# Transformer layer: differential attention, gated convolution, convolutional FFN, layer norms

A Trainium2 kernel in Tile, and a series of changes to it. Each change is traced through the code, then its result is given.

The kernel computes one layer on a 1024 by 1024 input. `split` cuts fp32 operands into F32R high and low parts, `mm3` adds three matmuls per product in PSUM, and the query, key, convolution, up and down projections use seven block products in place of eight. Attention heads and gated convolutions are projected in turn, and their 128-row blocks go to the DRAM tiles `cat_d`; `mixer` reloads them and splits them into `ring` tiles (block 3 into `c8`) for the output projection, except that the first half of block 7 is split straight from `ws[3]`. Layer norm, the gated FFN with its own convolution, and the down projection follow. The framework derives the waits from tile accesses, gives slots at first writes in code order per tag, and `after` adds a few ordering edges.

## The inputs

The reference program's inputs, by name, type and shape:

~~~text
x: float32 [1, 1024, 1024]
w_in: float32 [1, 1024, 3072]
lambda_q1: float32 [1, 64]
lambda_k1: float32 [1, 64]
lambda_q2: float32 [1, 64]
lambda_k2: float32 [1, 64]
attn_norm_g: float32 [1, 128]
conv_w: float32 [1, 3, 512]
w_out: float32 [1, 1024, 1024]
ln1_g: float32 [1, 1024]
ln1_b: float32 [1, 1024]
ffn_w_up: float32 [1, 1024, 5632]
ffn_conv_w: float32 [1, 3, 2816]
ffn_conv_b: float32 [1, 2816]
ffn_w_down: float32 [1, 2816, 1024]
ln2_g: float32 [1, 1024]
ln2_b: float32 [1, 1024]
~~~

## The kernel

This version passes the check below.

~~~python
from contextlib import ExitStack
import concourse.bass as bass
import concourse.tile as tile
from concourse import mybir
from concourse.masks import make_identity
from concourse._compat import with_exitstack
F32 = mybir.dt.float32
F32R = mybir.dt.float32r
BF16 = mybir.dt.bfloat16
AF = mybir.ActivationFunctionType
ALU = mybir.AluOpType
AX = mybir.AxisListType
PSUM = bass.MemoryType.PSUM
P = 128
S = 1024
D = 1024
NT = S // P
NK = D // P
H = 4
DH = 64
FF = 2816
NF = FF // P
ALPHA = 2.0 ** 0.25
LAM_INIT = 0.8 - 0.6
EPS = 1e-5
QC = 256
NEG = -1e30
NKEEP = 3
NEARLY = 4
VORDER = (0, 4, 1, 5, 2, 6, 3, 7)
NWARM = 16
FIN = 5
OWED = (0, 1)
NTHIRD = 7
RMS_AT = [(c, 1) for c in range(4)]
K_ORDER = (4, 5, 0, 1, 2, 6, 7, 3)
OPS = ("11", "t1", "t2", "22", "t3", "21", "t4")
@with_exitstack
def layer_kernel(ctx: ExitStack, tc: tile.TileContext, x, xt, w_in, w_v, lam, vecs, w_out, ln, w_up, w_down, out):
    nc = tc.nc
    V, A, T, G = nc.vector, nc.scalar, nc.tensor, nc.gpsimd
    SQ = nc.sync
    def after(late, early):
        tc.add_manual_dep(late.ins, early.ins.name, mybir.DependencyInfo(
            mybir.DependencyClass.NoSync, mybir.DependencyReason.DATA), reason="order")
    def pool(name, stack=None, side=None, space=None, **kw):
        args = dict(name=name, bufs=1, reuse_waits="tile")
        if space is not None:
            args["space"] = space
        if side is not None:
            args["side"] = side
        return (stack or ctx).enter_context(tc.tile_pool(**args))
    def split(hi, lo, src, scale=None, eng=None):
        if scale is None:
            A.copy(hi, src)
            (eng or V).tensor_tensor(lo, src, hi.bitcast(F32), op=ALU.subtract)
        else:
            A.mul(hi, src, scale)
            V.scalar_tensor_tensor(lo, src, scale, hi.bitcast(F32), op0=ALU.mult, op1=ALU.subtract)
    def mm3(ps, lh, ll, rh, rl, first, last, **kw):
        T.matmul(ps, lh, rh, start=first, stop=False, **kw)
        T.matmul(ps, lh, rl, start=False, stop=False, **kw)
        T.matmul(ps, ll, rh, start=False, stop=last, **kw)
    def parts(ring, a, eng=None):
        v = ring.tile([P, 2, 4, P], F32R, name="a", tag="ring", bufs=RING[0])
        split(v[:, 0], v[:, 1], a, eng=eng)
        return v
    def block_product(ring, ps, a, ops, n, first, v=None):
        v = parts(ring, a) if v is None else v
        hi, lo = v[:, 0], v[:, 1]
        bh, bl = ops[n]
        for k in range(4):
            mm3(ps, hi[:, k, :], lo[:, k, :], bh[:, k, :], bl[:, k, :], first and k == 0, k == 3,
                skip_group_check=True)
    RING = [6]
    def flat(v):
        return v[:, :, :].rearrange("p a b -> p (a b)")
    def pair(ring, tp, wa, wb, ops, X, Z, Y, c11=None, c12=None, early=False, eng=V, ready=None, lean=False):
        a11, a12, a21, a22 = wa[:, 0:4, :], wa[:, 4:8, :], wb[:, 0:4, :], wb[:, 4:8, :]
        def tmp(n):
            return tp.tile([P, 4, P], F32, name=n, tag=n)
        if not early:
            block_product(ring, X, a11, ops, "11", True)
            p1 = flat(tmp("p1"))
            A.copy(p1, X)
        v1 = v2 = None
        if ready:
            v1, s2, v2 = ready
            s1 = None
        else:
            s1 = tmp("s1")
            eng.tensor_tensor(s1, a21, a22, op=ALU.add)
        block_product(ring, Z, s1, ops, "t1", True, v1)
        p5 = flat(tmp("p5"))
        A.copy(p5, Z)
        if not ready:
            s2 = s1 if lean else tmp("s2")
            eng.tensor_tensor(s2, s1, a11, op=ALU.subtract)
        block_product(ring, X, s2, ops, "t2", False, v2)
        u2 = flat(tmp("u2"))
        A.copy(u2, X)
        s4 = s2 if lean else tmp("s1")
        eng.tensor_tensor(s4, a12, s2, op=ALU.subtract)
        block_product(ring, Z, s4, ops, "22", False)
        c12 = u2 if c12 is None else c12
        V.tensor_tensor(c12, Z, u2, op=ALU.add)
        s3 = a21 if lean else tmp("s2")
        eng.tensor_tensor(s3, a11, a21, op=ALU.subtract)
        block_product(ring, X, s3, ops, "t3", False)
        V.tensor_tensor(p5, X, p5, op=ALU.add)
        if not early:
            Y = Z if Y is None else Y
            block_product(ring, Y, a12, ops, "21", True)
            c11 = p1 if c11 is None else c11
            V.tensor_tensor(c11, Y, p1, op=ALU.add)
        block_product(ring, X, a22, ops, "t4", False)
        return c11, c12, X, p5
    const = pool("const")
    dram = ctx.enter_context(tc.tile_pool(name="dram", bufs=1, space=bass.MemoryType.DRAM))
    act_d = dram.tile([NF, P, S], F32, name="act_d")
    h1_d = dram.tile([NT, P, D], F32, name="h1_d")
    v_d = dram.tile([2, P, H, NT, P], F32, name="v_d")
    cat_d = [[dram.tile([P, 512], F32, name=f"cat_d{k}_{c}") for c in range(2)] for k in range(8)]
    ident = const.tile([P, P], F32, name="ident")
    make_identity(nc, ident)
    identb = const.tile([P, P], BF16, name="identb")
    G.tensor_copy(identb, ident)
    mhalf = const.tile([P, 1], F32, name="mhalf")
    G.memset(mhalf, -0.5)
    epsc = const.tile([P, 1], F32, name="epsc")
    G.memset(epsc, EPS)
    ones = const.tile([P, P], F32R, name="ones")
    maskb = const.tile([P, P], BF16, name="maskb")
    G.memset(maskb, 0.0)
    G.affine_select(out=maskb, in_=maskb, pattern=[[-1, P]], compare_op=ALU.is_ge, fill=NEG,
                    base=0, channel_multiplier=1)
    G.memset(ones.bitcast(F32), 1.0 / P)
    xop_st, ab = ExitStack(), ExitStack()
    xop = {n: pool(f"xop_{n}", xop_st) for n in OPS}
    wraw = pool("wraw", side="right")
    xb = {n: [xop[n].tile([P, 4, 512], F32R, name=f"xb_{n}{c}", tag=f"xb_{n}{c}") for c in "hl"] for n in OPS}
    p_tr = pool("p_tr", ab, space=PSUM)
    p_pj = pool("p_pj", ab, space=PSUM)
    p_pv = pool("p_pv", ab, space=PSUM)
    st0 = ExitStack()
    ini = pool("ini", st0, side="right")
    p_in = pool("p_in", st0, space=PSUM, side="right")
    xpl = [pool(f"xs{i}", st0, side="right") for i in range(2)]
    xs = {t: xpl[i // 5].tile([P, NK, P], F32, name=f"xt{t}", tag="xt", bufs=(5, 3)[i // 5])
          for i, t in enumerate(VORDER)}
    wv = []
    NRAW = 3
    def load_wv(k0):
        raw = wraw.tile([P, 2, 512], F32, name=f"wv{k0}_r", tag="wr", bufs=NRAW)
        w_ = ini.tile([P, 2, 2, 512], F32R, name=f"wv{k0}_s", tag="wv", bufs=4)
        wv.extend((w_[:, 0, i, :], w_[:, 1, i, :]) for i in range(2))
        parts = ((0, 1), (1, 2)) if k0 == 0 else ((0, 2),)
        def load(i):
            a, b = parts[i]
            SQ.dma_start(raw[:, a:b, :], w_v[:, k0 + a:k0 + b, :])
            split(w_[:, 0, a:b, :], w_[:, 1, a:b, :], raw[:, a:b, :])
        return load
    def put(n, ts, v, eng=None):
        split(xb[n][0][:, :, ts], xb[n][1][:, :, ts], v, eng=eng)
    vparts = {}
    def x_operands(t, halves=(0, 1)):
        vp = vparts.get(t) or [None] * NK
        for i in halves:
            src = xs[t][:, 4 * i:4 * i + 4, :]
            ts = slice(t % 4 * P, (t % 4 + 1) * P)
            n = ("11", "21") if t < 4 else (None, "22")
            if n[i]:
                put(n[i], ts, src)
                vp[4 * i:4 * i + 4] = [[xb[n[i]][c][:, k, ts] for c in range(2)] for k in range(4)]
            else:
                b12 = ini.tile([P, 2, 4, P], F32R, name=f"b12_{t}", tag="b12", bufs=2)
                split(b12[:, 0], b12[:, 1], src)
                vp[4 * i:4 * i + 4] = [[b12[:, c, k, :] for c in range(2)] for k in range(4)]
        vparts[t] = vp
    def x_combine(t):
        ts = slice((t - 4) * P, (t - 3) * P)
        lo_, hi_ = xs[t][:, 0:4, :], xs[t][:, 4:8, :]
        b11, b21 = xs[t - 4][:, 0:4, :], xs[t - 4][:, 4:8, :]
        def tmp(n, a, b):
            v = ini.tile([P, 4, P], F32, name=n, tag=n if n in ("t1", "t2") else "t34", bufs=2)
            V.tensor_tensor(v, a, b, op=ALU.subtract)
            return v
        t1 = tmp("t1", lo_, b11)
        put("t1", ts, t1)
        t2 = tmp("t2", hi_, t1)
        put("t2", ts, t2)
        t3 = tmp("t3", hi_, lo_)
        put("t3", ts, t3)
        t4 = tmp("t4", b21, t2)
        put("t4", ts, t4)
    def v_mm(ps, t, k):
        xh, xl = vparts[t][k]
        mm3(ps, xh, xl, wv[k][0], wv[k][1], k == 0, k == NK - 1)
    def v_out(ps, t):
        vs = ini.tile([P, 2, 512], F32R, name=f"vs{t}", tag="vs", bufs=2)
        split(vs[:, 0, :], vs[:, 1, :], ps)
        for c in range(2):
            SQ.dma_start(v_d[c][:, :, t, :], vs[:, c, :].bitcast(F32).rearrange("p (h d) -> p h d", h=H))
    pv_ = {}
    def bank_of(t):
        pv_[t] = p_in.tile([P, 512], F32, name=f"vps{t}", tag="v", bufs=4)
    def load_x(t, halves=(0, 1)):
        for i in halves:
            SQ.dma_start(xs[t][:, 4 * i:4 * i + 4, :], xt[t][:, 4 * i:4 * i + 4, :])
    wt = p_tr.tile([P, 4, P], F32, name="wt", tag="tr", bufs=1)
    for i in range(NWARM):
        T.transpose(wt[:, i % 4, :], ident, ident)
    for t in (0, 4):
        bank_of(t)
    load0 = load_wv(0)
    load0(0)
    load_x(0, (0,))
    x_operands(0, (0,))
    load0(1)
    load_x(4, (0,))
    x_operands(4, (0,))
    load_wv(2)(0)
    load_x(0, (1,))
    load_x(4, (1,))
    x_operands(0, (1,))
    x_operands(4, (1,))
    load_wv(4)(0)
    load_wv(6)(0)
    for t in VORDER[2:]:
        SQ.dma_start(xs[t], xt[t])
    for k0 in (0, 1, 2, 4, 6):
        for t in (0, 4):
            for k in ((k0,) if k0 < 2 else (k0, k0 + 1)):
                v_mm(pv_[t], t, k)
    for t in (0, 4):
        v_out(pv_[t], t)
    x_operands(VORDER[2])
    for n, t in enumerate(VORDER[2:], 2):
        bank_of(t)
        if n + 1 < NT:
            x_operands(VORDER[n + 1])
        if n % 2 == 0:
            x_combine(VORDER[n - 1])
        elif n == NT - 1:
            x_combine(t)
        for k in range(NK):
            v_mm(pv_[t], t, k)
        v_out(pv_[t], t)
    cols = const.tile([P, vecs.shape[1]], F32, name="cols")
    SQ.dma_start(cols, vecs)
    fcw = lambda j, f: cols[:, j * NF + f:j * NF + f + 1]
    fcb = lambda f: cols[:, 66 + f:67 + f]
    cw = lambda j, c: cols[:, 88 + 4 * j + c:89 + 4 * j + c]
    gm = const.tile([P, 1], F32, name="gm")
    V.tensor_scalar(gm, cols[:, 100:101], -0.5 * (1.0 - LAM_INIT), None, op0=ALU.mult)
    gp = const.tile([P, 1], F32, name="gp")
    V.tensor_scalar(gp, cols[:, 100:101], 1.5 * (1.0 - LAM_INIT), None, op0=ALU.mult)
    lt = ini.tile([P, 4, DH], F32, name="lt")
    SQ.dma_start(lt, lam.rearrange("(o a) d -> o a d", o=1).broadcast_to([P, 4, DH]))
    lp = ini.tile([P, 2, DH], F32, name="lp")
    V.tensor_tensor(lp, lt[:, 0:4:2, :], lt[:, 1:4:2, :], op=ALU.mult)
    ls = const.tile([P, 2], F32, name="ls")
    V.reduce_sum(ls, lp, axis=AX.X)
    le = const.tile([P, 2], F32, name="le")
    A.activation(le, ls, AF.Exp)
    nlam = const.tile([P, 1], F32, name="nlam")
    V.tensor_tensor(nlam, le[:, 1:2], le[:, 0:1], op=ALU.subtract)
    V.tensor_scalar(nlam, nlam, -LAM_INIT, None, op0=ALU.add)
    st0.close()
    p_sc = pool("p_sc", ab, space=PSUM, side="right")
    qk = pool("qk", ab, side="right")
    at = pool("at", ab, side="right")
    wt_ = pool("wtmp", ab, side="right")
    wp = pool("wab", ab, side="right")
    uw = pool("uw", ab, side="right")
    kz = pool("kz", ab, side="right")
    def wpair(f0, f1, src, pl, tags, bufs):
        res = []
        for f, tag, b in zip((f0, f1), tags, bufs):
            w = pl.tile([P, NK, P], F32, name=f"w{f}", tag=tag, bufs=b)
            SQ.dma_start(w, src[f])
            res.append(w)
        return res
    def project(b0, b1, c11=None, c12=None):
        wa, wb = wpair(b0, b1, w_in, wraw, ("wr", "wr"), (NRAW, NRAW))
        X = p_pj.tile([P, 512], F32, name=f"X{b0}", tag="pj", bufs=2)
        Z = p_pj.tile([P, 512], F32, name=f"Z{b0}", tag="pj", bufs=2)
        return pair(wp, wt_, wa, wb, xb, X, Z, None, c11, c12, lean=True)
    RING[0] = 4
    c0, c1 = slice(0, 512), slice(512, 1024)
    klo = []
    for m in range(2):
        kl = kz.tile([P, S], F32R, name=f"klo{m}", tag=f"klo{m}")
        G.memset(kl[(1 - m) * DH:(2 - m) * DH].bitcast(F32), 0.0)
        klo.append(kl)
    rms, post = [], []
    def normalise(h, c, osb):
        sq = at.tile([P, QC], F32, name="sq", tag="sq")
        V.tensor_tensor(sq, osb, osb, op=ALU.mult)
        sqh = at.tile([P, QC], F32R, name="sqh", tag="sqh")
        sql = at.tile([P, QC], F32R, name="sql", tag="sql")
        split(sqh, sql, sq)
        mq = p_pv.tile([P, 512], F32, name="mq", tag="pv", bufs=1)
        T.matmul(mq[:, :QC], ones, sqh, start=True, stop=False)
        T.matmul(mq[:, :QC], ones, sql, start=False, stop=True)
        me = at.tile([P, QC], F32, name="me", tag="sq")
        A.activation(me, mq[:, :QC], AF.Identity, bias=epsc)
        y = at.tile([P, QC], F32, name="y", tag="sql")
        A.activation(y, me, AF.Ln)
        A.activation(y, y, AF.Exp, scale=-0.5)
        G.tensor_tensor(me, me, y, op=ALU.mult)
        G.tensor_tensor(me, me, y, op=ALU.mult)
        G.tensor_scalar(me, me, gm, gp, op0=ALU.mult, op1=ALU.add)
        G.tensor_tensor(y, y, me, op=ALU.mult)
        G.tensor_tensor(osb, y, osb, op=ALU.mult)
        SQ.dma_start(cat_d[h][c // 2][:, c % 2 * QC:(c % 2 + 1) * QC], osb)
    def attention(h):
        q2 = [qk.tile([P, S], F32R, name=f"q{m}_{h}", tag=f"q{m}") for m in range(2)]
        k2 = [qk.tile([P, S], F32R, name=f"k{m}_{h}", tag=f"k{m}") for m in range(2)]
        def put_q(cs, v):
            for m in range(2):
                a_, b_ = slice(m * DH, (m + 1) * DH), slice((1 - m) * DH, (2 - m) * DH)
                A.mul(q2[m][a_, cs], v[a_], DH ** -0.5)
                V.scalar_tensor_tensor(q2[m][b_, cs], v[a_], DH ** -0.5, q2[m][a_, cs].bitcast(F32),
                                       op0=ALU.mult, op1=ALU.subtract)
        def put_k(cs, v):
            for m in range(2):
                a_, b_ = slice(m * DH, (m + 1) * DH), slice((1 - m) * DH, (2 - m) * DH)
                A.copy(k2[m][a_, cs], v[a_])
                A.copy(k2[m][b_, cs], v[a_])
                V.tensor_tensor(klo[m][a_, cs], v[a_], k2[m][a_, cs].bitcast(F32), op=ALU.subtract)
        qa, qb, ka, kb = project(h, H + h)
        put_k(c1, kb)
        put_q(c1, qb)
        put_q(c0, qa)
        put_k(c0, ka)
        vhl = at.tile([P, 2, NT, P], F32R, name=f"vhl{h}", tag="vhl")
        for c in range(2):
            SQ.dma_start(vhl[:, c].bitcast(F32), v_d[c][:, h])
        vh, vl = vhl[:, 0], vhl[:, 1]
        def spread(c, qi, pm, pa):
            i, nkb = 2 * c + qi, 2 * c + 2
            for j0 in range(0, i + 1, 4):
                nj = min(4, i + 1 - j0)
                tp = p_tr.tile([P, 4, P], F32, name="tp", tag="tr", bufs=1)
                for j in range(nj):
                    T.transpose(tp[:, j, :], pm[0][:, (j0 + j) * P:(j0 + j + 1) * P], ident)
                g = pa[j0 // 4]
                split(g[:, 0, 0:nj, qi * P:(qi + 1) * P], g[:, 1, 0:nj, qi * P:(qi + 1) * P], tp[:, :nj, :])
            if qi == 0:
                return
            o = p_pv.tile([P, 512], F32, name="o", tag="pv", bufs=1)
            for j in range(nkb):
                qs = slice(P if j == nkb - 1 else 0, QC)
                mm3(o[:, qs], vh[:, j, :], vl[:, j, :], pa[j // 4][:, 0, j % 4, qs], pa[j // 4][:, 1, j % 4, qs],
                    j == 0, j == nkb - 1, skip_group_check=True)
            osb = at.tile([P, QC], F32, name="osb", tag="osb")
            A.copy(osb, o[:, :QC])
            rms.append(lambda: normalise(h, c, osb))
        for c in range(S // QC):
            nkb = 2 * c + 2
            pa = [at.tile([P, 2, 4, QC], F32R, name=f"pa{h}_{c}_{g}", tag="pa", bufs=2) for g in range((nkb + 3) // 4)]
            for qi in range(2):
                i = 2 * c + qi
                n = (i + 1) * P
                qs = slice(i * P, (i + 1) * P)
                if post:
                    post.pop(0)()
                nm = at.tile([P, 2], F32, name="nm", tag="nm", bufs=3)
                sm = at.tile([P, 2], F32, name="sm", tag="sm", bufs=3)
                pm = []
                for m in range(2):
                    if i >= 4 or m == 0:
                        sc_ = p_sc.tile([P, S], F32, name="sc", tag="sc", bufs=2)
                    sc = sc_[:, m * 512:] if i < 4 else sc_
                    for b0 in range(0, n, 512):
                        b1 = min(n, b0 + 512)
                        bs = slice(b0, max(b1, b0 + 256))
                        T.matmul(sc[:, bs], q2[m][:, qs], k2[m][:, bs], start=True, stop=False)
                        T.matmul(sc[:, bs], q2[m][:, qs], klo[m][:, bs], start=False, stop=b1 < n)
                    T.matmul(sc[:, qs], identb, maskb, start=False, stop=True)
                    V.tensor_reduce(nm[:, m:m + 1], sc[:, :n], axis=AX.X, op=ALU.max, negate=True)
                    if i >= 4 or m == 0:
                        pt_ = at.tile([P, S], F32, name=f"p{m}", tag="p", bufs=3)
                    pt = pt_[:, m * 512:] if i < 4 else pt_
                    A.activation(pt[:, :n], sc[:, :n], AF.Exp, bias=nm[:, m:m + 1], accum_out=sm[:, m:m + 1])
                    pm.append(pt)
                if rms and (c, qi) in RMS_AT:
                    rms.pop(0)()
                rc = at.tile([P, 2], F32, name="rc", tag="rc", bufs=3)
                V.reciprocal(rc, sm)
                cc = at.tile([P, 1], F32, name="cc", tag="cc", bufs=3)
                V.tensor_tensor(cc, rc[:, 1:2], nlam, op=ALU.mult)
                A.mul(pm[0][:, :n], pm[0][:, :n], rc[:, 0:1])
                V.scalar_tensor_tensor(pm[0][:, :n], pm[1][:, :n], cc, pm[0][:, :n],
                                       op0=ALU.mult, op1=ALU.add)
                post.append(lambda c=c, qi=qi, pm=pm, pa=pa: spread(c, qi, pm, pa))
    def convolve(j):
        w = uw.tile([P, S], F32, name=f"w{j}", tag="w")
        u = us[j]
        V.tensor_scalar(w, u[:, 2:S + 2], cw(2, j), None, op0=ALU.mult)
        V.scalar_tensor_tensor(w, u[:, 1:S + 1], cw(1, j), w, op0=ALU.mult, op1=ALU.add)
        V.scalar_tensor_tensor(w, u[:, 0:S], cw(0, j), w, op0=ALU.mult, op1=ALU.add)
        ws[j] = w
    def gate_out(j, halves):
        for cs, v in halves:
            V.tensor_tensor(ws[j][:, cs], v, ws[j][:, cs], op=ALU.mult)
            if j < 3 or cs is c1:
                SQ.dma_start(cat_d[4 + j][cs.start // 512], ws[j][:, cs])
    us, ws = {}, {}
    def new_u(j):
        us[j] = uw.tile([P, S + 2], F32, name=f"u{j}", tag="u")
        G.memset(us[j][:, 0:2], 0.0)
        return us[j][:, 2:514], us[j][:, 514:S + 2]
    def conv_1(j):
        ca, cb, va, vb = project(16 + j, 20 + j, *new_u(j))
        V.tensor_tensor(cb, vb, cb, op=ALU.mult)
        V.tensor_tensor(ca, va, ca, op=ALU.mult)
        convolve(j)
    def conv_2(j):
        ua, ub = new_u(j + 1)
        _, _, ba, bb = project(16 + j + 1, 12 + j, ua, ub)
        gate_out(j, ((c1, bb), (c0, ba)))
    def conv_3(j):
        va, vb, ba, bb = project(20 + j + 1, 12 + j + 1)
        ca, cb = us[j + 1][:, 2:514], us[j + 1][:, 514:S + 2]
        V.tensor_tensor(ca, va, ca, op=ALU.mult)
        V.tensor_tensor(cb, vb, cb, op=ALU.mult)
        convolve(j + 1)
        gate_out(j + 1, ((c0, ba), (c1, bb)))
    fill = [lambda f=f, j=j: f(j) for j in (0, 2) for f in (conv_1, conv_2, conv_3)]
    CONV = (fill[0:1], fill[1:3], fill[3:4], fill[4:6])
    nc.scalar.preload_act_table_set("natural_log_exp_and_others")
    for h in range(H):
        attention(h)
        for step in CONV[h] if h < H - 1 else [post.pop(0)] + CONV[h]:
            step()
        if post:
            post.pop(0)()
    rms.pop(0)()
    xop_st.close()
    RING[0] = 7
    p8_st, hop_st, cp_st, d_st = ExitStack(), ExitStack(), ExitStack(), ExitStack()
    e0 = pool("e0", p8_st)
    cat = {(0, 7): e0.tile([P, 2, 512], F32R, name="c0_7", tag="ring", bufs=RING[0])}
    split(cat[0, 7][:, 0], cat[0, 7][:, 1], ws[3][:, c0])
    ab.close()
    p8 = pool("p8", p8_st, space=PSUM)
    ew = pool("ew", p8_st, side="right")
    late_p = [pool(f"hop{n}", hop_st) for n in range(4)]
    hop = pool("hop", hop_st)
    gp = pool("gp", d_st)
    cc = pool("cc", cp_st, side="right")
    cx = pool("cx", cp_st, side="right")
    cp = pool("cp", cp_st, side="right")
    LATE_OPS = ("t2", "22", "t3", "t4")
    hb = {}
    def wtile(shape, name):
        n = nw[0] % 5
        nw[0] += 1
        if n < NRAW:
            return wraw.tile(shape, F32, name=name, tag="wr", bufs=NRAW)
        return ew.tile(shape, F32, name=name, tag="wg", bufs=5 - NRAW)
    nw = [0]
    def bank(name):
        return p8.tile([P, 512], F32, name=name, tag="b", bufs=8)
    def bcast_row(pl, i, name):
        tl = pl.tile([P, D], F32, name=name, tag=name)
        SQ.dma_start(tl, ln[i:i + 1, :].broadcast_to([P, D]))
        return tl
    def layer_norm(pl, r, dst, gt, bt):
        st = pl.tile([P, 2, 6], F32, name="st", tag="st", bufs=3)
        for i in range(2):
            V.bn_stats(st[:, i, :], r[:, i * 512:(i + 1) * 512])
        mv = pl.tile([P, 2], F32, name="mv", tag="mv", bufs=3)
        V.bn_aggr(mv, st)
        ve = pl.tile([P, 1], F32, name="ve", tag="ve", bufs=3)
        G.tensor_scalar(ve, mv[:, 1:2], EPS, None, op0=ALU.add)
        rs = pl.tile([P, 1], F32, name="rs", tag="rs", bufs=3)
        G.tensor_tensor(rs, ve, mhalf, op=ALU.pow)
        V.scalar_tensor_tensor(r, r, mv[:, 0:1], gt, op0=ALU.subtract, op1=ALU.mult)
        return V.scalar_tensor_tensor(dst, r, rs, bt, op0=ALU.mult, op1=ALU.add)
    def transposed(src, k0):
        ps = p8.tile([P, 4, P], F32, name="trp", tag="b", bufs=8)
        for j in range(4):
            T.transpose(ps[:, j, :], src[:, (k0 + j) * P:(k0 + j + 1) * P], ident)
        return ps
    def put(n, t, v):
        if n not in hb:
            pl = late_p[LATE_OPS.index(n)] if n in LATE_OPS else hop
            hb[n] = [pl.tile([P, 4, 512], F32R, name=f"hb_{n}{c}", tag=f"hb_{n}{c}") for c in "hl"]
        ts = slice(t % 4 * P, (t % 4 + 1) * P)
        split(hb[n][0][:, :, ts], hb[n][1][:, :, ts], v)
    wo = {}
    def weights(i):
        k = K_ORDER[i]
        raw = wtile([P, 2, 512], f"wo{k}_r")
        SQ.dma_start(raw, w_out[k * P:(k + 1) * P, :].rearrange("p (a b) -> p a b", a=2))
        w = late_p[i // 2].tile([P, 4, 512], F32R, name=f"wo{k}", tag=f"hb_{LATE_OPS[i // 2]}{'hl'[i % 2]}")
        split(w[:, 0:2], w[:, 2:4], raw)
        wo[k] = w
    def mixer(i, half):
        k = K_ORDER[i]
        if (half, k) in cat:
            return
        cr = cc.tile([P, 512], F32, name="cr", tag="cr", bufs=4)
        last_load[0] = SQ.dma_start(cr, cat_d[k][half])
        if i < NK - 1:
            c = e0.tile([P, 2, 512], F32R, name=f"c{half}_{k}", tag="ring", bufs=RING[0])
        else:
            c = cx.tile([P, 2, 512], F32R, name=f"c{half}_{k}", tag="c8")
        split(c[:, 0], c[:, 1], cr)
        cat[half, k] = c
    xr, acc, last_norm, last_load = {}, {}, [None], [None]
    def rows(t):
        xr[t] = cx.tile([P, D], F32, name=f"xr{t}", tag="xr", bufs=5)
        d = SQ.dma_start(xr[t], x[t * P:(t + 1) * P, :])
        if t < 2:
            after(d, last_load[0])
    def banks(t):
        acc[t] = [bank(f"op{t}_{d}") for d in range(2)]
    def mms(t, i):
        k = K_ORDER[i]
        c, w, ts = cat[t // 4, k], wo[k], slice(t % 4 * P, (t % 4 + 1) * P)
        for d in range(2):
            mm3(acc[t][d], c[:, 0, ts], c[:, 1, ts], w[:, d], w[:, 2 + d], i == 0, i == NK - 1)
    def norm(t):
        r = xr[t]
        for d in range(2):
            ds_ = slice(d * 512, (d + 1) * 512)
            V.scalar_tensor_tensor(r[:, ds_], r[:, ds_], ALPHA, acc[t][d], op0=ALU.mult, op1=ALU.add)
        last_norm[0] = layer_norm(cp, r, r, g1, b1)
        SQ.dma_start(h1_d[t], r)
    def first_half(t):
        put("11", t, transposed(xr[t], 0))
        put("21", t, transposed(xr[t], 4))
    diff = {}
    def old_rows(t):
        diff[t] = cx.tile([P, 512], F32, name=f"diff{t}", tag="diff", bufs=4)
        SQ.dma_start(diff[t], h1_d[t - 4][:, 0:512])
    def norm_diff(t):
        norm(t)
        V.tensor_tensor(diff[t], xr[t][:, 0:512], diff[t], op=ALU.subtract)
    def second_half(t):
        v = diff[t]
        put("t1", t, transposed(v, 0))
        V.tensor_tensor(v, xr[t][:, 512:D], v, op=ALU.subtract)
    def late(n, t):
        r = xr[t]
        if n == "t2":
            src = diff[t]
        elif n == "22":
            src = r[:, 512:D]
        elif n == "t3":
            src = r[:, 0:512]
            V.tensor_tensor(src, r[:, 512:D], src, op=ALU.subtract)
        else:
            src = cc.tile([P, 512], F32, name=f"b21_{t}", tag="cr", bufs=4)
            SQ.dma_start(src, h1_d[t - 4][:, 512:D])
            V.tensor_tensor(src, src, diff[t], op=ALU.subtract)
        put(n, t, transposed(src, 0))
    early, gates = {}, {}
    def wgate(f):
        w = wtile([P, NK, P], f"w{f}")
        d = SQ.dma_start(w, w_up[f])
        if f in (0, 1, 2, 3, NF):
            after(d, last_load[0])
        return w
    def gate_parts(f):
        w = wgate(f)
        gates[f] = w, parts(e0, w[:, 0:4, :]), parts(e0, w[:, 4:8, :])
    then = {(2, 2): [lambda: norm(1)], (2, 5): [lambda: first_half(0)], (3, 2): [lambda: first_half(1)],
            (3, 6): [lambda: first_half(2)], (4, 5): [lambda: first_half(3)], (7, 4): [lambda: gate_parts(0)],
            (7, 7): [lambda: gate_parts(1)]}
    for i in range(NK):
        then.setdefault((3, i), []).append(lambda i=i: mixer(i, 1))
    for t in range(4, NT - 1):
        then.setdefault((t + 1, 6), []).insert(0, lambda t=t: second_half(t))
    for t in range(2):
        banks(t)
    for i in range(NK):
        weights(i)
        mixer(i, 0)
        if i == 5:
            for t in range(2):
                rows(t)
            g1, b1 = bcast_row(cp, 0, "g1"), bcast_row(cp, 1, "b1")
        for t in range(2):
            mms(t, i)
    for t in range(2, NT):
        banks(t)
        rows(t)
        if t >= 4:
            old_rows(t)
        if t == 2:
            norm(0)
        elif t <= 4:
            norm(t - 1)
        else:
            norm_diff(t - 1)
        for i in range(NK):
            mms(t, i)
            for f in then.get((t, i), ()):
                f()
    def gate_half(f, second):
        if not second:
            X = bank(f"X{f}")
            block_product(e0, X, None, hb, "11", True, gates[f][1])
            p1 = gp.tile([P, 512], F32, name=f"p1_{f}", tag="p1", bufs=1)
            A.copy(p1, X)
            early[f] = [X, p1]
        else:
            X, p1 = early[f]
            Y = bank(f"Y{f}")
            block_product(e0, Y, None, hb, "21", True, gates[f][2])
            c11 = gp.tile([P, 512], F32, name=f"c11_{f}", tag="c11", bufs=NEARLY)
            V.tensor_tensor(c11, Y, p1, op=ALU.add)
            early[f] = gates[f][0], X, c11
    norm_diff(NT - 1)
    gate_half(0, False)
    gate_half(0, True)
    gate_parts(2)
    for t in (4, 5, 6):
        late("t2", t)
    gate_half(1, False)
    second_half(7)
    for t in (4, 5, 6):
        late("22", t)
    late("t2", 7)
    late("22", 7)
    gate_parts(3)
    gate_half(1, True)
    for t in (4, 5):
        late("t3", t)
    gate_half(2, False)
    for t in (6, 7):
        late("t3", t)
    wu0 = wgate(NF)
    s1 = gp.tile([P, 4, P], F32, name="s1_0", tag="s1", bufs=1)
    after(V.tensor_tensor(s1, wu0[:, 0:4, :], wu0[:, 4:8, :], op=ALU.add), last_norm[0])
    v1 = parts(e0, s1)
    gate_half(2, True)
    for t in (4, 5):
        late("t4", t)
    gate_half(3, False)
    for t in (6, 7):
        late("t4", t)
    V.tensor_tensor(s1, s1, early[0][0][:, 0:4, :], op=ALU.subtract)
    ready1 = v1, s1, parts(e0, s1)
    gate_half(3, True)
    cp_st.close()
    e1 = pool("e1", p8_st, side="right")
    dp = pool("dph", d_st)
    HK = NF // 2
    NTAIL, RT = 8, 5
    half1 = [NF - 3, NF - 2] + list(range(HK - 2))
    half2 = list(range(HK - 2, NF - 3)) + [NF - 1]
    def operand(src, which, i, tail=False, eng=None):
        if tail and not (which == "T" and i < HK - NTAIL + RT):
            v = ep.tile([P, 2, 512], F32R, name=f"{which}{i}", tag="ra", bufs=NF - NKEEP)
        else:
            v = e0.tile([P, 2, 512], F32R, name=f"{which}{i}", tag="ring", bufs=RING[0])
        split(v[:, 0, :], v[:, 1, :], src, eng=eng)
        return v
    act, b11, ready = [], [], []
    for f in range(NF):
        if f in early:
            wg, X, c11 = early[f]
        else:
            wg, X, c11 = wgate(f), bank(f"X{f}"), None
        wu = wu0
        if f:
            wu = e1.tile([P, NK, P], F32, name=f"w{NF + f}", tag="wu", bufs=2)
            SQ.dma_start(wu, w_up[NF + f])
        gs = dp.tile([P, S + 2], F32, name=f"gs{f}", tag="gs")
        G.memset(gs[:, 0:2], 0.0)
        if f in early:
            A.copy(gs[:, 2:514], c11)
        Z = bank(f"Z{f}")
        Y = None if f in early else bank(f"Y{f}")
        _, _, ua, ub = pair(e0, dp, wg, wu, hb, X, Z, Y, gs[:, 2:514], gs[:, 514:S + 2], f in early,
                            ready=None if f else ready1)
        if f == NF - 1:
            w2 = e1.tile([P, 2, 512], F32, name="b11_0", tag="wu", bufs=2)
            for i in range(2):
                w = w2[:, i, :]
                SQ.dma_start(w, w_down[half1[i] * P:(half1[i] + 1) * P, c0])
                b11.append(w)
                ready.append((operand(act[half1[i]][:, c0], "S", i), operand(w, "T", i)))
        t_ = dp.tile([P, S], F32, name=f"t{f}", tag="t")
        V.tensor_scalar(t_, gs[:, 2:S + 2], fcw(2, f), fcb(f), op0=ALU.mult, op1=ALU.add)
        V.scalar_tensor_tensor(t_, gs[:, 1:S + 1], fcw(1, f), t_, op0=ALU.mult, op1=ALU.add)
        V.scalar_tensor_tensor(t_, gs[:, 0:S], fcw(0, f), t_, op0=ALU.mult, op1=ALU.add)
        A.activation(t_, t_, AF.Silu)
        a_ = e1.tile([P, S], F32, name=f"act{f}", tag="act", bufs=NKEEP)
        V.tensor_tensor(a_[:, c0], ua, t_[:, c0], op=ALU.mult)
        V.tensor_tensor(a_[:, c1], ub, t_[:, c1], op=ALU.mult)
        if f < NF - NKEEP:
            SQ.dma_start(act_d[f], a_)
        act.append(a_)
    d_st.close()
    hop_st.close()
    e_st = ExitStack()
    ep = pool("eph", e_st)
    def wload(rows_, cols_, tag, also=None):
        res = []
        for k in rows_:
            if also:
                also(k)
            w = ep.tile([P, 512], F32, name=f"{tag}_{k}", tag=tag, bufs=len(rows_))
            SQ.dma_start(w, w_down[k * P:(k + 1) * P, cols_])
            res.append(w)
        return res
    def reload(k):
        if k < NF - NKEEP:
            act[k] = ep.tile([P, S], F32, name=f"ra{k}", tag="ra", bufs=NF - NKEEP)
            SQ.dma_start(act[k], act_d[k])
    def down(k, cols_, tag, bufs):
        w = ep.tile([P, 512], F32, name=f"{tag}_{k}", tag=tag, bufs=bufs)
        SQ.dma_start(w, w_down[k * P:(k + 1) * P, cols_])
        return w
    b12, b22 = [], []
    for i in range(HK + 4):
        if 2 <= i < HK:
            reload(half1[i])
            b11.append(down(half1[i], c0, "b11", HK - 2))
        if 2 <= i < HK + 2:
            reload(half2[i - 2])
            b12.append(down(half1[i - 2], c1, "b12", HK))
        if i >= 4:
            b22.append(down(half2[i - 4], c1, "b2", HK))
    a11, a21 = [act[k][:, c0] for k in half1], [act[k][:, c1] for k in half1]
    a12, a22 = [act[k][:, c0] for k in half2], [act[k][:, c1] for k in half2]
    def residual(half, cols_, tiles):
        for t in range(4):
            SQ.dma_start(tiles[t], h1_d[4 * half + t][:, cols_])
        return tiles
    def rtiles(name, tag, bufs):
        return [ep.tile([P, 512], F32, name=f"{name}_{t}", tag=tag, bufs=bufs) for t in range(4)]
    owed = []
    def mm_row(ps, op, t, first, last):
        s_, t_ = op
        ts = slice(t * P, (t + 1) * P)
        mm3(ps[t], s_[:, 0, ts], s_[:, 1, ts], t_[:, 0, :], t_[:, 1, :], first, last, skip_group_check=True)
    def product(ps, sa, tb, first, ntail=0, done=None, after={}, prompt=False):
        ops = []
        def mms(i, t):
            mm_row(ps, ops[i], t, first and i == 0, i == HK - 1)
            if i == HK - 1:
                if ntail or prompt:
                    done(t)
                else:
                    owed.append(lambda: done(t))
        for i in range(HK):
            tail = i >= HK - ntail
            ops.append((operand(sa(i), "S", i, tail), operand(tb(i), "T", i, tail)))
            if not tail:
                for t in range(4):
                    mms(i, t)
            if i in after:
                after[i]()
            if i in OWED:
                for _ in range(2):
                    if owed:
                        owed.pop(0)()
        for t in range(4):
            for i in range(HK - ntail, HK):
                mms(i, t)
    def add(x_, y_, op, out=None):
        if out is None:
            out = ep.tile([P, 512], F32, name="tm", tag="r", bufs=4)
        V.tensor_tensor(out, x_, y_, op=op)
        return out
    st = [e1.tile([P, 2, 6], F32, name=f"st2_{t}", tag="st2", bufs=NT) for t in range(NT)]
    def first_add(r, ps):
        return lambda t: V.scalar_tensor_tensor(r[t], r[t], ALPHA, ps[t], op0=ALU.mult, op1=ALU.add)
    def finish(t, r0, r1):
        mv = e1.tile([P, 2], F32, name="mv", tag="mv", bufs=3)
        V.bn_aggr(mv, st[t])
        ve = e1.tile([P, 1], F32, name="ve", tag="ve", bufs=3)
        G.tensor_scalar(ve, mv[:, 1:2], EPS, None, op0=ALU.add)
        rs = e1.tile([P, 1], F32, name="rs", tag="rs", bufs=3)
        G.tensor_tensor(rs, ve, mhalf, op=ALU.pow)
        for r, g, c in ((r0, g2[0], c0), (r1, g2[1], c1)):
            V.scalar_tensor_tensor(r, r, mv[:, 0:1], g, op0=ALU.subtract, op1=ALU.mult)
        for r, bb, c in ((r0, b2[0], c0), (r1, b2[1], c1)):
            V.scalar_tensor_tensor(r, r, rs, bb, op0=ALU.mult, op1=ALU.add)
            SQ.dma_start(out[t * P:(t + 1) * P, c], r)
    X = [bank(f"dx{t}") for t in range(4)]
    Z = [bank(f"dz{t}") for t in range(4)]
    rw = [wtile([P, 2, 512], f"rw{t}") for t in range(4)]
    r11 = residual(0, c0, [r[:, 0, :] for r in rw])
    r22 = residual(1, c1, [r[:, 1, :] for r in rw])
    def thirds(i):
        add(a11[i], a21[i], ALU.subtract, a21[i])
        add(a22[i], a21[i], ALU.subtract, a11[i])
        add(b22[i], b12[i], ALU.subtract, b12[i])
        add(b12[i], b11[i], ALU.add, b11[i])
    for j in range(HK + 2):
        if j < HK:
            op = ready.pop(0) if ready else (operand(a11[j], "S", j), operand(b11[j], "T", j))
            for t in range(4):
                mm_row(X, op, t, j == 0, j == HK - 1)
        if j >= 2:
            i = j - 2
            op = (operand(add(a21[i], a22[i], ALU.add), "S", i),
                  operand(add(b12[i], b11[i], ALU.subtract), "T", i))
            for t in range(4):
                mm_row(Z, op, t, i == 0, i == HK - 1)
            if j >= HK:
                for t in (0, 1) if j == HK else (2, 3):
                    first_add(r11, X)(t)
        if 3 <= j < NTHIRD + 3:
            thirds(j - 3)
    for t in range(4):
        owed.append(lambda t=t: first_add(r22, Z)(t))
    r12 = residual(0, c1, rtiles("r12", "r", 4))
    product(X, lambda i: a11[i], lambda i: b11[i], False, done=first_add(r12, X),
            after={2 * i: (lambda i=i: thirds(NTHIRD + i)) for i in range(HK - NTHIRD)})
    def done_p3(t):
        V.tensor_tensor(r12[t], r12[t], Z[t], op=ALU.add)
        owed.append(lambda: V.bn_stats(st[t][:, 1, :], r12[t]))
    product(Z, lambda i: add(a12[i], a11[i], ALU.subtract, a11[i]), lambda i: b22[i], False, done=done_p3, prompt=True)
    rows2 = [wtile([P, 2, 512], "g2"),
             e1.tile([P, 2, 512], F32, name="b2", tag="wu", bufs=2)]
    for i in range(2):
        SQ.dma_start(rows2[i], ln[2 + i:3 + i, :].rearrange("o (a b) -> o a b", a=2).broadcast_to([P, 2, 512]))
    g2, b2 = [[v[:, a, :] for a in range(2)] for v in rows2]
    b21 = [down(k, c0, "b2", HK) for k in half2]
    def done_p2(t):
        V.tensor_tensor(r11[t], r11[t], Z[t], op=ALU.add)
        V.bn_stats(st[t][:, 0, :], r11[t])
    product(Z, lambda i: a12[i], lambda i: b21[i], True, done=done_p2)
    def done_p7(t):
        V.tensor_tensor(r22[t], r22[t], X[t], op=ALU.add)
        owed.append(lambda: V.bn_stats(st[4 + t][:, 1, :], r22[t]))
    product(X, lambda i: a21[i], lambda i: b12[i], False, done=done_p7, prompt=True,
            after={FIN + t: (lambda t=t: finish(t, r11[t], r12[t])) for t in range(4)})
    r21 = residual(1, c0, rtiles("r21", "b12", HK))
    def done_p4(t):
        first_add(r21, X)(t)
        V.bn_stats(st[4 + t][:, 0, :], r21[t])
        finish(4 + t, r21[t], r22[t])
    product(X, lambda i: a22[i], lambda i: add(b21[i], b11[i], ALU.subtract, b11[i]), False, NTAIL, done=done_p4)
    e_st.close()
    p8_st.close()
def kernel(**inputs):
    import numpy as _np
    import concourse.bacc as _bacc
    from concourse.bass_utils import run_bass_kernel_spmd as _run
    a = {n: _np.asarray(v)[0] for n, v in inputs.items()}
    w_in = a["w_in"]
    vecs = _np.concatenate([a["ffn_conv_w"].reshape(3 * NF, P), a["ffn_conv_b"].reshape(NF, P),
                            a["conv_w"].reshape(12, P), a["attn_norm_g"].reshape(1, P)])
    def column_blocks(w):
        return w.reshape(NK, P, -1, P).transpose(2, 1, 0, 3)
    ins = {
        "x": a["x"],
        "xt": a["x"].reshape(NT, P, NK, P).transpose(0, 3, 2, 1),
        "w_in": column_blocks(w_in),
        "w_v": w_in[:, 1024:1536].reshape(NK, P, 512).transpose(1, 0, 2),
        "lam": _np.stack([a["lambda_q1"], a["lambda_k1"], a["lambda_q2"], a["lambda_k2"]]),
        "vecs": vecs.T,
        "w_out": a["w_out"],
        "ln": _np.stack([a["ln1_g"], a["ln1_b"], a["ln2_g"], a["ln2_b"]]),
        "w_up": column_blocks(a["ffn_w_up"]),
        "w_down": a["ffn_w_down"],
    }
    nc = _bacc.Bacc("TRN2", target_bir_lowering=False, num_devices=1, dynamic_dma_scratch_size=1024)
    arrays, args = {}, []
    for name, v in ins.items():
        v = _np.ascontiguousarray(v)
        arrays[f"in_{name}"] = v
        args.append(nc.dram_tensor(f"in_{name}", v.shape, mybir.dt.from_np(v.dtype), kind="ExternalInput").ap())
    args.append(nc.dram_tensor("out_0_dram", (S, D), F32, kind="ExternalOutput").ap())
    with tile.TileContext(nc) as tc:
        layer_kernel(tc, *args)
    r = _run(nc, [arrays], core_ids=[0])
    return r.results[0]["out_0_dram"].reshape(1, S, D)
~~~

## The check

Each version is built for the chip and then run in the instruction-level simulator with its race detector on. The run must end, and the outputs must be finite and agree with the reference within bounds. A version can fail by a data race (a PSUM bank conflict among them), a semaphore race, a deadlock, NaN or inf, wrong values, a read of memory that it has not written, or a refusal by the build. The simulator fills memory that was never written with NaN and refuses most reads of bytes that still belong to an earlier tile. Tile gives a tile its slot at its first write; tiles of one tag take their slots in the order in which the code first writes them, while other ready work may be reordered; a deadlock over slots is found when the kernel is built.

## Change 1, to the kernel above

~~~diff
--- before.py
+++ after.py
@@ -52,8 +52,8 @@
         return (stack or ctx).enter_context(tc.tile_pool(**args))
     def split(hi, lo, src, scale=None, eng=None):
         if scale is None:
-            A.copy(hi, src)
-            (eng or V).tensor_tensor(lo, src, hi.bitcast(F32), op=ALU.subtract)
+            return (A.copy(hi, src),
+                    (eng or V).tensor_tensor(lo, src, hi.bitcast(F32), op=ALU.subtract))
         else:
             A.mul(hi, src, scale)
             V.scalar_tensor_tensor(lo, src, scale, hi.bitcast(F32), op0=ALU.mult, op1=ALU.subtract)
@@ -405,8 +405,7 @@
     def gate_out(j, halves):
         for cs, v in halves:
             V.tensor_tensor(ws[j][:, cs], v, ws[j][:, cs], op=ALU.mult)
-            if j < 3 or cs is c1:
-                SQ.dma_start(cat_d[4 + j][cs.start // 512], ws[j][:, cs])
+            SQ.dma_start(cat_d[4 + j][cs.start // 512], ws[j][:, cs])
     us, ws = {}, {}
     def new_u(j):
         us[j] = uw.tile([P, S + 2], F32, name=f"u{j}", tag="u")
@@ -443,7 +442,7 @@
     p8_st, hop_st, cp_st, d_st = ExitStack(), ExitStack(), ExitStack(), ExitStack()
     e0 = pool("e0", p8_st)
     cat = {(0, 7): e0.tile([P, 2, 512], F32R, name="c0_7", tag="ring", bufs=RING[0])}
-    split(cat[0, 7][:, 0], cat[0, 7][:, 1], ws[3][:, c0])
+    split_7 = split(cat[0, 7][:, 0], cat[0, 7][:, 1], ws[3][:, c0])
     ab.close()
     p8 = pool("p8", p8_st, space=PSUM)
     ew = pool("ew", p8_st, side="right")
@@ -509,7 +508,10 @@
             c = e0.tile([P, 2, 512], F32R, name=f"c{half}_{k}", tag="ring", bufs=RING[0])
         else:
             c = cx.tile([P, 2, 512], F32R, name=f"c{half}_{k}", tag="c8")
-        split(c[:, 0], c[:, 1], cr)
+        parts_ = split(c[:, 0], c[:, 1], cr)
+        if half == 0 and i < 4:
+            for a_, b_ in zip(split_7, parts_):
+                after(a_, b_)
         cat[half, k] = c
     xr, acc, last_norm, last_load = {}, {}, [None], [None]
     def rows(t):
~~~

The change stores both halves of `ws[3]` to DRAM, makes `split` return its two instructions, and adds order edges that put `split_7` behind the first four half-0 splits in `mixer`. Two things are to be checked: whether those edges agree with the order in which the `ring` tiles of `e0` are first written, and whether `cat[0, 7]` still holds `ws[3][:, c0]` when `mms` reads it.

`c0_7` is the first `ring` tile of `e0`, and its first write is the `A.copy` of `split_7`. The next first writes in the code are the copies into `c0_4`, `c0_5`, `c0_0` and `c0_1`, made by `mixer` for `i` from 0 to 3. Tiles of one tag are first written in code order, so the copy into `c0_4` must follow the copy into `c0_7`. `after(a_, b_)` demands the reverse: the copy into `c0_7` must follow the copy into `c0_4`. That closes a circle of two instructions, although seven `ring` slots are free.

The loads into `cr` need no `ring` slot, so those for `i` from 0 to 3 take all four `cr` slots. Their splits are blocked, so none is released. The load for `i` equal to 4 needs a fifth, and the schedule stands still there.

At the second place the early `return` remains, seven half-0 tiles fit seven slots, and `cat[0, 7]` keeps its slot until its last reader, `mms(3, 6)`, so nothing would overwrite it before that. But `split_7` never fills it.

Verdict: it deadlocks.

Result: the version deadlocked.

~~~text
DeadlockException: Deadlock detected!
Tile cr_3816 (needed by I-3817, InstDMACopy from kernel.py::506) is waiting for a slot of tag 'cr' (without tag= or offset=, a tile's tag is its name) of pool 'cc' (bufs=4); all of that tag's slots are held by cr_3728, cr_3750, cr_3772, cr_3794.
If the tiles on a line above must be live at the same time, raise bufs= for their tag or give some of them another tag.
  line 878, in kernel: with tile.TileContext(nc) as tc:
~~~

## Change 2, to the kernel above

This one passes the check and is taken as given; a later change starts from it.

~~~diff
--- before.py
+++ after.py
@@ -52,8 +52,8 @@
         return (stack or ctx).enter_context(tc.tile_pool(**args))
     def split(hi, lo, src, scale=None, eng=None):
         if scale is None:
-            A.copy(hi, src)
-            (eng or V).tensor_tensor(lo, src, hi.bitcast(F32), op=ALU.subtract)
+            return (A.copy(hi, src),
+                    (eng or V).tensor_tensor(lo, src, hi.bitcast(F32), op=ALU.subtract))
         else:
             A.mul(hi, src, scale)
             V.scalar_tensor_tensor(lo, src, scale, hi.bitcast(F32), op0=ALU.mult, op1=ALU.subtract)
@@ -443,7 +443,7 @@
     p8_st, hop_st, cp_st, d_st = ExitStack(), ExitStack(), ExitStack(), ExitStack()
     e0 = pool("e0", p8_st)
     cat = {(0, 7): e0.tile([P, 2, 512], F32R, name="c0_7", tag="ring", bufs=RING[0])}
-    split(cat[0, 7][:, 0], cat[0, 7][:, 1], ws[3][:, c0])
+    split_7 = split(cat[0, 7][:, 0], cat[0, 7][:, 1], ws[3][:, c0])
     ab.close()
     p8 = pool("p8", p8_st, space=PSUM)
     ew = pool("ew", p8_st, side="right")
~~~

## Change 3, to the kernel above

~~~diff
--- before.py
+++ after.py
@@ -405,8 +405,7 @@
     def gate_out(j, halves):
         for cs, v in halves:
             V.tensor_tensor(ws[j][:, cs], v, ws[j][:, cs], op=ALU.mult)
-            if j < 3 or cs is c1:
-                SQ.dma_start(cat_d[4 + j][cs.start // 512], ws[j][:, cs])
+            SQ.dma_start(cat_d[4 + j][cs.start // 512], ws[j][:, cs])
     us, ws = {}, {}
     def new_u(j):
         us[j] = uw.tile([P, S + 2], F32, name=f"u{j}", tag="u")
@@ -442,8 +441,7 @@
     RING[0] = 7
     p8_st, hop_st, cp_st, d_st = ExitStack(), ExitStack(), ExitStack(), ExitStack()
     e0 = pool("e0", p8_st)
-    cat = {(0, 7): e0.tile([P, 2, 512], F32R, name="c0_7", tag="ring", bufs=RING[0])}
-    split(cat[0, 7][:, 0], cat[0, 7][:, 1], ws[3][:, c0])
+    cat = {}
     ab.close()
     p8 = pool("p8", p8_st, space=PSUM)
     ew = pool("ew", p8_st, side="right")
@@ -501,8 +499,6 @@
         wo[k] = w
     def mixer(i, half):
         k = K_ORDER[i]
-        if (half, k) in cat:
-            return
         cr = cc.tile([P, 512], F32, name="cr", tag="cr", bufs=4)
         last_load[0] = SQ.dma_start(cr, cat_d[k][half])
         if i < NK - 1:
~~~

The change stores the first half of `ws[3]` to `cat_d[7][0]` and lets `mixer` load and split it like the other blocks, in place of the direct split before `ab.close()`. Two things are to be checked: whether the store to `cat_d[7][0]` completes before `mixer` loads it, and whether the `ring` slots of `e0` suffice for the new order of first writes.

`gate_out(3, ...)` now stores both halves of `ws[3]`, so `cat_d[7][0]` has one writer, the `c0` store. Its reader is the load in `mixer(6, 0)`, later in the code. Both are on `SQ`, and the Trainium skill's page "DMA: Bandwidth & Descriptors" says that a shared queue does not order a read behind a write; the completion semaphore does. The framework tracks the DRAM tile and emits that wait. The release of `ws[3]` also depends on the store as an accessor, so pools opened after `ab.close()` cannot take its bytes early. The store precedes the load.

Half 0 first writes seven `ring` tiles, for `i` from 0 to 6, into `RING[0]` = 7 slots; `c0_3` goes to tag `c8`. In half 1, `mixer(i, 1)` stands behind `mms(3, i)`, the last reader of half-0 tile `i`, so each new tile finds one released and seven stay live.

Each `cr` tile is dead after its own split, so four slots carry all 16 loads. Every slot wait points to earlier code, and no circle forms.

Verdict: it passes the check.

Result: the version passed the check.

## Change 4, on top of change 2

~~~diff
--- before.py
+++ after.py
@@ -501,15 +501,16 @@
         wo[k] = w
     def mixer(i, half):
         k = K_ORDER[i]
-        if (half, k) in cat:
-            return
         cr = cc.tile([P, 512], F32, name="cr", tag="cr", bufs=4)
         last_load[0] = SQ.dma_start(cr, cat_d[k][half])
         if i < NK - 1:
             c = e0.tile([P, 2, 512], F32R, name=f"c{half}_{k}", tag="ring", bufs=RING[0])
         else:
             c = cx.tile([P, 2, 512], F32R, name=f"c{half}_{k}", tag="c8")
-        split(c[:, 0], c[:, 1], cr)
+        parts_ = split(c[:, 0], c[:, 1], cr)
+        if half == 0 and i < 4:
+            for a_, b_ in zip(split_7, parts_):
+                after(a_, b_)
         cat[half, k] = c
     xr, acc, last_norm, last_load = {}, {}, [None], [None]
     def rows(t):
~~~

The change removes the early return from `mixer`, so that block 7 of half 0 is also loaded from DRAM, and orders `split_7` behind the first four half-0 splits. Two things are to be checked: whether `cat_d[7][0]` has been written when `mixer` loads it, and whether the new edges agree with the order of first writes among the `ring` tiles of `e0`.

`gate_out` still stores under `if j < 3 or cs is c1`. For `j` equal to 3 only `c1` passes, so nothing writes `cat_d[7][0]`. Without the early return, `mixer(6, 0)` loads this unwritten tile. That is a real fault, but the scheduler stops before it reaches this load.

The build must first find a schedule. The first `ring` tile of `e0` in code order is the `c0_7` made before `ab.close()`, and its first write is the `A.copy` of `split_7`. The copies into `c0_4`, `c0_5`, `c0_0` and `c0_1` follow in `mixer`, so by the order within a tag the copy into `c0_4` waits for that of `split_7`. `after(a_, b_)` makes the copy of `split_7` wait for the copy into `c0_4`. Neither can go.

The `cr` loads for `i` from 0 to 3 fill the four slots of `cr`, and their blocked splits release none. The load for `i` equal to 4 asks for a fifth slot and gets none, so the build deadlocks before the unwritten read is met.

Verdict: it deadlocks.

Result: the version deadlocked.

~~~text
DeadlockException: Deadlock detected!
Tile cr_3815 (needed by I-3816, InstDMACopy from kernel.py::505) is waiting for a slot of tag 'cr' (without tag= or offset=, a tile's tag is its name) of pool 'cc' (bufs=4); all of that tag's slots are held by cr_3727, cr_3749, cr_3771, cr_3793.
If the tiles on a line above must be live at the same time, raise bufs= for their tag or give some of them another tag.
  line 877, in kernel: with tile.TileContext(nc) as tc:
~~~

## Change 5, on top of change 3

~~~diff
--- before.py
+++ after.py
@@ -40,9 +40,6 @@
     nc = tc.nc
     V, A, T, G = nc.vector, nc.scalar, nc.tensor, nc.gpsimd
     SQ = nc.sync
-    def after(late, early):
-        tc.add_manual_dep(late.ins, early.ins.name, mybir.DependencyInfo(
-            mybir.DependencyClass.NoSync, mybir.DependencyReason.DATA), reason="order")
     def pool(name, stack=None, side=None, space=None, **kw):
         args = dict(name=name, bufs=1, reuse_waits="tile")
         if space is not None:
@@ -120,7 +117,7 @@
     act_d = dram.tile([NF, P, S], F32, name="act_d")
     h1_d = dram.tile([NT, P, D], F32, name="h1_d")
     v_d = dram.tile([2, P, H, NT, P], F32, name="v_d")
-    cat_d = [[dram.tile([P, 512], F32, name=f"cat_d{k}_{c}") for c in range(2)] for k in range(8)]
+    cat_d = [dram.tile([P, S], F32, name=f"cat_d{k}") for k in range(8)]
     ident = const.tile([P, P], F32, name="ident")
     make_identity(nc, ident)
     identb = const.tile([P, P], BF16, name="identb")
@@ -313,7 +310,7 @@
         G.tensor_scalar(me, me, gm, gp, op0=ALU.mult, op1=ALU.add)
         G.tensor_tensor(y, y, me, op=ALU.mult)
         G.tensor_tensor(osb, y, osb, op=ALU.mult)
-        SQ.dma_start(cat_d[h][c // 2][:, c % 2 * QC:(c % 2 + 1) * QC], osb)
+        SQ.dma_start(cat_d[h][:, c * QC:(c + 1) * QC], osb)
     def attention(h):
         q2 = [qk.tile([P, S], F32R, name=f"q{m}_{h}", tag=f"q{m}") for m in range(2)]
         k2 = [qk.tile([P, S], F32R, name=f"k{m}_{h}", tag=f"k{m}") for m in range(2)]
@@ -405,7 +402,7 @@
     def gate_out(j, halves):
         for cs, v in halves:
             V.tensor_tensor(ws[j][:, cs], v, ws[j][:, cs], op=ALU.mult)
-            SQ.dma_start(cat_d[4 + j][cs.start // 512], ws[j][:, cs])
+            SQ.dma_start(cat_d[4 + j][:, cs], ws[j][:, cs])
     us, ws = {}, {}
     def new_u(j):
         us[j] = uw.tile([P, S + 2], F32, name=f"u{j}", tag="u")
@@ -437,13 +434,12 @@
         if post:
             post.pop(0)()
     rms.pop(0)()
+    ab.close()
     xop_st.close()
     RING[0] = 7
     p8_st, hop_st, cp_st, d_st = ExitStack(), ExitStack(), ExitStack(), ExitStack()
+    p8 = pool("p8", p8_st, space=PSUM)
     e0 = pool("e0", p8_st)
-    cat = {}
-    ab.close()
-    p8 = pool("p8", p8_st, space=PSUM)
     ew = pool("ew", p8_st, side="right")
     late_p = [pool(f"hop{n}", hop_st) for n in range(4)]
     hop = pool("hop", hop_st)
@@ -477,7 +473,7 @@
         rs = pl.tile([P, 1], F32, name="rs", tag="rs", bufs=3)
         G.tensor_tensor(rs, ve, mhalf, op=ALU.pow)
         V.scalar_tensor_tensor(r, r, mv[:, 0:1], gt, op0=ALU.subtract, op1=ALU.mult)
-        return V.scalar_tensor_tensor(dst, r, rs, bt, op0=ALU.mult, op1=ALU.add)
+        V.scalar_tensor_tensor(dst, r, rs, bt, op0=ALU.mult, op1=ALU.add)
     def transposed(src, k0):
         ps = p8.tile([P, 4, P], F32, name="trp", tag="b", bufs=8)
         for j in range(4):
@@ -497,23 +493,21 @@
         w = late_p[i // 2].tile([P, 4, 512], F32R, name=f"wo{k}", tag=f"hb_{LATE_OPS[i // 2]}{'hl'[i % 2]}")
         split(w[:, 0:2], w[:, 2:4], raw)
         wo[k] = w
+    cat = {}
     def mixer(i, half):
         k = K_ORDER[i]
-        cr = cc.tile([P, 512], F32, name="cr", tag="cr", bufs=4)
-        last_load[0] = SQ.dma_start(cr, cat_d[k][half])
+        cr = cc.tile([P, 512], F32, name="cr", tag="cr", bufs=3)
+        SQ.dma_start(cr, cat_d[k][:, half * 512:(half + 1) * 512])
         if i < NK - 1:
             c = e0.tile([P, 2, 512], F32R, name=f"c{half}_{k}", tag="ring", bufs=RING[0])
         else:
             c = cx.tile([P, 2, 512], F32R, name=f"c{half}_{k}", tag="c8")
         split(c[:, 0], c[:, 1], cr)
         cat[half, k] = c
-    xr, acc, last_norm, last_load = {}, {}, [None], [None]
+    xr, acc = {}, {}
     def rows(t):
         xr[t] = cx.tile([P, D], F32, name=f"xr{t}", tag="xr", bufs=5)
-        d = SQ.dma_start(xr[t], x[t * P:(t + 1) * P, :])
-        if t < 2:
-            after(d, last_load[0])
-    def banks(t):
+        SQ.dma_start(xr[t], x[t * P:(t + 1) * P, :])
         acc[t] = [bank(f"op{t}_{d}") for d in range(2)]
     def mms(t, i):
         k = K_ORDER[i]
@@ -525,7 +519,7 @@
         for d in range(2):
             ds_ = slice(d * 512, (d + 1) * 512)
             V.scalar_tensor_tensor(r[:, ds_], r[:, ds_], ALPHA, acc[t][d], op0=ALU.mult, op1=ALU.add)
-        last_norm[0] = layer_norm(cp, r, r, g1, b1)
+        layer_norm(cp, r, r, g1, b1)
         SQ.dma_start(h1_d[t], r)
     def first_half(t):
         put("11", t, transposed(xr[t], 0))
@@ -551,16 +545,14 @@
             src = r[:, 0:512]
             V.tensor_tensor(src, r[:, 512:D], src, op=ALU.subtract)
         else:
-            src = cc.tile([P, 512], F32, name=f"b21_{t}", tag="cr", bufs=4)
+            src = cc.tile([P, 512], F32, name=f"b21_{t}", tag="cr", bufs=3)
             SQ.dma_start(src, h1_d[t - 4][:, 512:D])
             V.tensor_tensor(src, src, diff[t], op=ALU.subtract)
         put(n, t, transposed(src, 0))
     early, gates = {}, {}
     def wgate(f):
         w = wtile([P, NK, P], f"w{f}")
-        d = SQ.dma_start(w, w_up[f])
-        if f in (0, 1, 2, 3, NF):
-            after(d, last_load[0])
+        SQ.dma_start(w, w_up[f])
         return w
     def gate_parts(f):
         w = wgate(f)
@@ -573,18 +565,15 @@
     for t in range(4, NT - 1):
         then.setdefault((t + 1, 6), []).insert(0, lambda t=t: second_half(t))
     for t in range(2):
-        banks(t)
+        rows(t)
     for i in range(NK):
         weights(i)
         mixer(i, 0)
-        if i == 5:
-            for t in range(2):
-                rows(t)
+        if i == 1:
             g1, b1 = bcast_row(cp, 0, "g1"), bcast_row(cp, 1, "b1")
         for t in range(2):
             mms(t, i)
     for t in range(2, NT):
-        banks(t)
         rows(t)
         if t >= 4:
             old_rows(t)
@@ -633,7 +622,7 @@
         late("t3", t)
     wu0 = wgate(NF)
     s1 = gp.tile([P, 4, P], F32, name="s1_0", tag="s1", bufs=1)
-    after(V.tensor_tensor(s1, wu0[:, 0:4, :], wu0[:, 4:8, :], op=ALU.add), last_norm[0])
+    V.tensor_tensor(s1, wu0[:, 0:4, :], wu0[:, 4:8, :], op=ALU.add)
     v1 = parts(e0, s1)
     gate_half(2, True)
     for t in (4, 5):
~~~

The change merges the halves of each `cat_d` block into one tile, removes `after` and its edges, folds `banks` into `rows`, reorders pool opening and closing, and gives `cr` three buffers. Two things are to be checked: whether each half load of `cat_d[k]` waits for every store to its columns, and whether the slot waits for `cr`, `ring` and `wtile` tiles can all be met without the edges.

Each `cat_d[k]` is now one tile of 1024 columns. For `k` below 4, `normalise` stores four pieces of 256 columns; for the others, `gate_out` stores `c0` and `c1`. All these stores stand at or before the last `rms.pop(0)()`, and every `mixer` load stands behind it. A half load overlaps two pieces or one half, and the tracked accesses make it wait for those stores.

In code order, a `cr` tile is loaded and consumed before the next one, in `mixer` and in `late`, so three slots suffice, and both now ask for `bufs=3`. `ring` holds seven half-0 tiles; `mixer(i, 1)` follows `mms(3, i)`, which frees one. `wgate` keeps five tiles, two in `wg` and three in `wr`, exactly the slots of `wtile`; the next request comes at `f` = 4, behind the last read of `w0` at `f` = 0.

Thus each slot wait points to earlier code. The removed edges carried no data: reads of `wu0` and `xr` are tracked by themselves. The `after` left in `product` is its own parameter, so no name is missing.

Verdict: it passes the check.

Result: the version passed the check.
